# A change to a kernel

A Trainium2 kernel in raw Bass. Each change is traced through the code before it is run; then its result is given, and at the end why.

## The inputs

From the reference program:

~~~python
D_MODEL = 1024
BATCH = 1
SEQ = 256
DEPTH = 1
BRANCH_WIDTH = D_MODEL // 2
N_BRANCH = 3
ATT_HEADS = 4
ATT_HEAD_DIM = BRANCH_WIDTH // (2 * ATT_HEADS)
ATT_V_DIM = 2 * ATT_HEAD_DIM
ROPE_THETA = 10000.0
Q_BLOCK = 128
HY_WIDTH = BRANCH_WIDTH
HY_ORDER = 2
HY_SHORT = 3
HY_BANDS = 16
HY_EMB = 1 + 2 * HY_BANDS
HY_FILTER_HIDDEN = 64
HY_FAST_DECAY = 0.3
HY_SLOW_DECAY = 1.5
HY_TARGET = 1e-2
HY_SHIFT = 0.05
CF_WIDTH = BRANCH_WIDTH
CF_KERNEL = 31
Q_COLS = ATT_HEADS * 2 * ATT_HEAD_DIM
K_COLS = ATT_HEADS * 2 * ATT_HEAD_DIM
V_COLS = ATT_HEADS * ATT_V_DIM
HY_COLS = (HY_ORDER + 1) * HY_WIDTH
CF_COLS = 2 * CF_WIDTH
GATE_COLS = N_BRANCH * D_MODEL
IN_COLS = Q_COLS + K_COLS + V_COLS + HY_COLS + CF_COLS + GATE_COLS
N_EXPERTS = 32
TOP_K = 4
EXPERT_FF = D_MODEL
SWIGLU_LIMIT = 7.0
SWIGLU_ALPHA = 1.702
EPS = 1e-6
kernel_name = 'hybrid_parallel_diffattn_hyena_conformer_moe'
~~~

The reference program's inputs, by name, type and shape:

~~~text
x: float32 [1, 256, 1024]
c: float32 [1, 1024]
norm1_g: float32 [1, 1024]
norm2_g: float32 [1, 1024]
w_ada: float32 [1, 1024, 6144]
b_ada: float32 [1, 6144]
w_in: float32 [1, 1024, 7168]
b_in: float32 [1, 7168]
q_norm_g: float32 [1, 64]
k_norm_g: float32 [1, 64]
lam_q1: float32 [1, 64]
lam_k1: float32 [1, 64]
lam_q2: float32 [1, 64]
lam_k2: float32 [1, 64]
subln_g: float32 [1, 128]
hy_conv_w: float32 [1, 3, 1536]
hy_conv_b: float32 [1, 1536]
hf_w1: float32 [1, 33, 64]
hf_b1: float32 [1, 64]
hf_w2: float32 [1, 64, 64]
hf_b2: float32 [1, 64]
hf_w3: float32 [1, 64, 64]
hf_b3: float32 [1, 64]
hf_freq: float32 [1, 64]
hf_w4: float32 [1, 64, 2048]
hy_bias: float32 [1, 2, 512]
cf_dw_w: float32 [1, 31, 512]
cf_dw_b: float32 [1, 512]
cf_ln_g: float32 [1, 512]
cf_ln_b: float32 [1, 512]
w_branch: float32 [1, 3, 512, 1024]
w_out: float32 [1, 1024, 1024]
w_router: float32 [1, 1024, 32]
b_router: float32 [1, 32]
w_gu: float32 [1, 32, 1024, 2048]
b_gu: float32 [1, 32, 2048]
w_down: float32 [1, 32, 1024, 1024]
b_down: float32 [1, 32, 1024]
~~~

## The kernel

This version passes the check below. Parts that the changes do not touch are left out, as marked.

~~~python
import math
from contextlib import ExitStack
import numpy as np
import concourse.bass as bass
from concourse import mybir
P = 128
D = 1024
SEQ = 256
TT = SEQ // P
KT = D // P
W = 512
WT = W // P
HEADS, HD = 4, 64
# ... lines 14 to 17 left out
EXPERTS, TOPK, FF = 32, 4, 1024
EPS = 1e-6
LIMIT, ALPHA = 7.0, 1.702
LAM_INIT = 0.8 - 0.6 * math.exp(-0.3 * 0)
# ... lines 22 to 27 left out
PAIRS = EXPERTS // 2
# ... lines 29 to 38 left out
V_ADA, V_N1, V_BIN, V_SUB, V_DWB, V_LNG, V_LNB, V_C, V_HYB = 0, 16, 24, 68, 69, 73, 77, 81, 89
NET_Z = 2 * W
NET_W = NET_Z + SEQ
NET_B = NET_W + 3 * HF_HID
NET_COLS = NET_B + 4
# ... lines 44 to 56 stand in the diff
    jobs += [(f"hyT{g}{t}", "act") for g in range(3) for t in range(TT)]
    jobs += [(f"u0{m}", "dve") for m in (0, 2, 1, 3)] + [("q0", "dve"), ("q1", "dve"), ("mean", "dve")]
    jobs += [("inv00", "dve"), ("inv01", "dve"), ("var", "dve"), ("k0", "dve"), ("k1", "dve")]
    jobs += [(f"u1{m}", "dve") for m in (0, 2, 1, 3)] + [("v0", "dve"), ("v1", "dve")]
    jobs += [("inv10", "dve"), ("inv11", "dve"), ("gate0", "act"), ("zT0", "act"), ("zT1", "act")]
    jobs += [(f"qkT{j}{t}", "act") for j in range(2) for t in range(TT)]
    for h in range(HEADS + 2):
        if h < HEADS:
            jobs += [(f"score{h}{c}", "act") for c in range(2)]
        if h:
            jobs += [(f"gate{h}", "act")]
        if h > 1:
            jobs += [(f"o{h - 2}", "dve")]
        if 0 < h <= HEADS:
            jobs += [(f"aT{h - 1}", "act")]
    jobs += [("gate6", "act"), ("gate7", "act"), ("oT0", "act"), ("oT1", "act")]
    jobs += [(f"gate{i}", "act") for i in range(8, 12)]
    jobs += [(f"merge{n}{m}", "dve") for n in range(3) for m in range(4)]
    jobs += [(f"adab{i}", "act") for i in range(8)]
    jobs += [(f"out{t}{c}", "dve") for t in range(TT) for c in range(2)]
    jobs += [(f"h2T{t}{c}", "act") for t in range(TT) for c in range(2)]
    jobs += [("logits", "dve"), ("rank", "dve")]
    return jobs
JOBS = front_jobs()
JOB = {name: n for n, (name, _) in enumerate(JOBS)}
EMPTIED_BY = dict(JOBS)
ORDINAL = {}
for _e in ("act", "dve"):
    for _n, _name in enumerate(n for n, e in JOBS if e == _e):
        ORDINAL[_name] = _n + 1
CHUNKS = [("ada", i, f"ada{i}") for i in range(4)]
CHUNKS += [("in", CF_GATE, "cg1"), ("in", CF_VALUE, "ca1")]
CHUNKS += [("in", c, f"hy{2 * i + 1}") for i, c in enumerate(HY_CHUNKS)]
CHUNKS += [("in", 0, "q1"), ("in", 1, "k1"), ("in", 2, "v1")]
_gates = [("in", c, f"gate{2 * i + 1}") for i, c in enumerate(GATE_CHUNKS)]
# ... lines 92 to 98 stand in the diff
MISC = [(f"gather{i}", "act") for i in range(4)]
MISC += [("turn_a", "act"), ("hidT_a0", "act"), ("hidT_a1", "act")]
MISC += [(f"add_a{i}", "dve") for i in range(4)]
MISC += [("turn_b", "act"), ("hidT_b0", "act"), ("hidT_b1", "act")]
MISC += [(f"add_b{i}", "dve") for i in range(4)]
MISC_NO = {name: n for n, (name, _) in enumerate(MISC)}
MISC_BY = dict(MISC)
MISC_ORD = {}
MISC_COUNT = {}
for _e in ("act", "dve"):
    _names = [n for n, e in MISC if e == _e]
    MISC_COUNT[_e] = len(_names)
    for _n, _name in enumerate(_names):
# ... lines 112 to 114 left out
        self.eng, self.sem, self.n = eng, sem, 0
# ... lines 116 to 119 left out
    def wait(self, n=None):
        self.eng.wait_ge(self.sem, self.n if n is None else n)
class LoopSteps:
    def __init__(self, eng, sem, before):
        self.eng, self.sem, self.before, self.n = eng, sem, before, 0
# ... lines 125 to 127 left out
    def wait(self):
        self.eng.wait_ge(self.sem, self.before + self.n)
BODY_STEPS = 4
def build_layer(nc, a, out):
    ctx = ExitStack()
    with ctx:
        def sb(name, shape, dt=F32):
            return ctx.enter_context(nc.sbuf_tensor(f"{name}_sb", shape, dt))
        def sem(name):
            return ctx.enter_context(nc.semaphore(name))
        bank = [ctx.enter_context(nc.psum_tensor(f"bank{i}", [P, 512], F32)) for i in range(8)]
# ... lines 139 to 141 left out
        vec = sb("vec", [P, 3, P])
# ... lines 143 to 159 left out
        before = sb("before", [P, P])
# ... lines 161 to 177 left out
        dft_f = view(area_7, 0, [TT, 768])
        dft_i = view(area_7, 1536, [4, SEQ])
        gates = [view(area_7, 0, [KT, SEQ]), view(area_1, 0, [KT, SEQ]), view(area_1, 2048, [KT, SEQ])]
        w_router = view(area_7, 2048, [KT, EXPERTS])
        spectra = view(area_2, 0, [2, 5, W])
# ... lines 183 to 195 left out
        window = view(area_6, 512, [TT, W])
# ... lines 197 to 210 left out
        h2T = hT
        hidT = view(area_4, 0, [KT, P])
        y_s = view(area_4, 1024, [D])
# ... lines 214 to 217 left out
        turned = view(area_8, 512, [SEQ])
# ... lines 219 to 222 left out
        cond, cond_sig = small[:, 0:8], small[:, 8:16]
# ... lines 224 to 238 left out
        sub_gain = small[:, 210:211]
# ... lines 240 to 246 left out
        cond_rep = view(area_h, 1472, [KT, 32])
        mlp_y = view(area_h, 0, [4, SEQ])
        filter_net = area_1[:, 0:NET_COLS]
# ... lines 250 to 255 left out
        products_ready = sem("products_ready")
# ... lines 257 to 261 left out
        vec_landed = sem("vec_landed")
        mlp_landed = sem("mlp_landed")
        x_landed = sem("x_landed")
        x_again_landed = sem("x_again_landed")
        window_landed = sem("window_landed")
        dft_landed = sem("dft_landed")
        hyena_landed = sem("hyena_landed")
        attn_landed = sem("attn_landed")
        router_landed = sem("router_landed")
# ... lines 271 to 280 left out
        cond_ready = sem("cond_ready")
        xn_ready = sem("xn_ready")
# ... lines 283 to 287 left out
        sig_ready = sem("sig_ready")
# ... lines 289 to 313 left out
        gate_up_read = sem("gate_up_read")
        y_done = sem("y_done")
        y_read = sem("y_read")
        misc_done = sem("misc_done")
        misc_out = {"act": sem("misc_out_act"), "dve": sem("misc_out_dve")}
# ... lines 319 to 321 left out
        sigmoid_done = sem("sigmoid_done")
        hid_ready = sem("hid_ready")
# ... lines 324 to 330 stand in the diff
        def wait_chunk(eng, kind, i):
            n = CHUNK_NO[kind, i]
            eng.wait_ge(slot_landed[n % WEIGHT_SLOTS], 16 * (n // WEIGHT_SLOTS + 1))
        def wait_emptied(eng, name):
            eng.wait_ge(emptied[EMPTIED_BY[name]], ORDINAL[name])
        def open_bank(pe, name):
# ... lines 337 to 346 stand in the diff
            if kind == "in":
                return a["w_in"][0, :, i * W:(i + 1) * W].rearrange("(k p) m -> p k m", p=P)
            if kind == "branch":
                return a["w_branch"][0, i].rearrange("(k p) m -> p k m", p=P)
            return a["w_out"][0, i * W:(i + 1) * W, :].rearrange("(k p) m -> p k m", p=P)
        def slot_view(kind, i):
            cols = W if kind in ("ada", "in") else D
# ... lines 354 to 363 left out
        def moe_bank(name):
            return bank[6 + MISC_NO[name] % 2]
        def open_misc(pe, i, name):
            n = MISC_NO[name]
            prev = MISC[n - 2][0]
            by = MISC_BY[prev]
            body = 1 if n >= 2 else 0
            pe.wait_ge(misc_out[by], i * MISC_COUNT[by] + body * MISC_COUNT[by] + MISC_ORD[prev])
            return moe_bank(name)
# ... lines 373 to 375 left out
        def wait_misc_out(pe, i, name):
            by = MISC_BY[name]
            pe.wait_ge(misc_out[by], i * MISC_COUNT[by] + MISC_COUNT[by] + MISC_ORD[name])
# ... lines 379 to 386 stand in the diff
                    wait_freed(n - WEIGHT_SLOTS)
                sp.dma_start(slot_view(kind, i), chunk_source(kind, i))\
                    .then_inc(slot_landed[n % WEIGHT_SLOTS], 16)
            def wait_freed(n):
                user = CHUNKS[n][2]
                if isinstance(user, str):
                    sp.wait_ge(products_ready, JOB[user] + 1)
                else:
# ... lines 395 to 404 stand in the diff
            sp.dma_start(hy_bias, a["hy_bias"][0:1].to_broadcast([P, 2, W])).then_inc(hyena_landed, 16)
            for n in range(5, NF):
                load_chunk(n)
            def wait_used(i, b, c):
                if c < 7:
                    sp.wait_ge(weights_used, i * 20 + 10 * b + c + 1)
                elif c == 7:
                    sp.wait_ge(gate_up_done, i * 4 + 2 * b + 2)
                elif c < 11:
                    sp.wait_ge(weights_used, i * 20 + 10 * b + c)
                else:
                    sp.wait_ge(y_done, i * 4 + 2 * b + 2)
# ... lines 417 to 421 left out
            def load_moe(b, c, j):
# ... lines 423 to 430 left out
                sp.dma_start(dst, src).then_inc(moe_chunk_landed(b, c), 16)
            def load_bias(b, j):
                e0 = j * 4 + 2 * b
                sp.dma_start(bias[0:2, :], a["b_experts"][bass.ds(e0, 2), :]).then_inc(bias_landed, 16)
# ... lines 435 to 445 left out
            def one_pass(p, first=False):
                i0 = p * BODIES
                for c in range(AHEAD):
# ... lines 449 to 452 left out
                    elif c == WEIGHT_SLOTS:
                        sp.wait_ge(h2_ready, 2 * TT)
                    else:
                        sp.wait_ge(products_ready, JOB["logits"] + 1)
# ... lines 457 to 463 left out
            sp.wait_ge(flag_ready, 1)
# ... lines 465 to 468 left out
            for t in range(TT):
                if t == 0:
                    sp.wait_ge(out_ready, 1)
                sp.dma_start(out[0, t * P:(t + 1) * P, :], x[:, t, :]).then_inc(stored, 16)
            sp.wait_ge(stored, 16 * TT)
        @block.gpsimd
        def _(pool):
# ... lines 476 to 498 left out
            pool.wait_ge(products_ready, JOB["hyT21"] + 1)
            for t in range(TT):
                pool.dma_start(qkv[:, :, t, :], a["b_in"][0:1, 0:3 * W].rearrange("o (j m) -> o j m", m=W)
                               .to_broadcast([P, 3, W])).then_inc(attn_landed, 16)
            pool.dma_start(rope[:, :, :, :], a["rope"].rearrange("c (t p) m -> p c t m", p=P)).then_inc(attn_landed, 16)
            pool.dma_start(head_rows[:, :], a["head_rows"].to_broadcast([P, 6 * HD])).then_inc(attn_landed, 16)
            pool.wait_ge(products_ready, JOB["inv11"] + 1)
            pool.dma_start(w_router[:, :, :], a["w_router"][0].rearrange("(k p) m -> p k m", p=P)).then_inc(router_landed, 16)
            pool.dma_start(b_router[:, :], a["b_router"].to_broadcast([P, EXPERTS])).then_inc(router_landed, 16)
# ... lines 508 to 511 left out
            pool.wait_ge(products_ready, JOB["oT1"] + 1)
            pool.dma_start(x[:, :, :], a["x"][0].rearrange("(t p) m -> p t m", p=P)).then_inc(x_again_landed, 16)
            pool.dma_start(scratch, a["norm2_g"].to_broadcast([P, D])).then_inc(gain2_landed, 16)
        @block.tensor
        def _(pe):
            def job(name):
                return open_bank(pe, name)
# ... lines 519 to 521 left out
            pe.wait_ge(mlp_landed, 16)
            def ada(i):
                b = job(f"ada{i}")
                w = slot_view("ada", i)
                pe.wait_ge(cond_ready, 1)
                wait_chunk(pe, "ada", i)
                for k in range(KT):
                    g = k % 4
# ... lines 530 to 538 stand in the diff
                                        start=t == 0, stop=t == TT - 1)
                    end(ins)
            def mlp(n):
                b = job(f"mlp{n}")
# ... lines 543 to 545 left out
                for half in range(2):
                    ins = pe.matmul(b[half * HF_HID:(half + 1) * HF_HID, 0:SEQ], w, x_in, start=True, stop=True)
                end(ins)
            mlp(0)
# ... lines 550 to 556 stand in the diff
                for t in range(TT):
                    for o in range(2):
                        b = job(f"filter{o}{s}{t}")
# ... lines 560 to 571 stand in the diff
                    for t in range(TT):
                        c = (2 * i + kk) * P
# ... lines 574 to 581 stand in the diff
                for m in range(4):
                    c = 4 * i + m
                    ins = pe.matmul(b[:, c:c + 1], part[:, i, m * P:(m + 1) * P], mean_col[:, 0:1],
# ... lines 585 to 591 stand in the diff
                wait_chunk(pe, kind, i)
                for m in range(2):
                    for k in range(KT):
                        ins = pe.matmul(b[:, m * SEQ:(m + 1) * SEQ], w[:, k, (m0 + m) * P:(m0 + m + 1) * P],
                                        hT[:, k, :], start=k == 0, stop=k == KT - 1)
                end(ins)
            def token_major(name, i, t):
                b = job(name)
                w = slot_view("in", i)
                wait_chunk(pe, "in", i)
                for k in range(KT):
                    ins = pe.matmul(b[:, :], hT[:, k, t * P:(t + 1) * P], w[:, k, :],
                                    start=k == 0, stop=k == KT - 1)
                end(ins)
            wait_emptied(pe, "xT2")
            wait_emptied(pe, "xT3")
            for i in range(2):
                channel_major(f"cg{i}", "in", CF_GATE, 2 * i)
            for i in range(2):
                channel_major(f"ca{i}", "in", CF_VALUE, 2 * i)
# ... lines 612 to 618 stand in the diff
                    b = job(f"hyT{g}{t}")
                    for m in range(WT):
                        ins = pe.transpose(b[:, m * P:(m + 1) * P],
                                           hy_cv[:, g * WT + m, t * P:(t + 1) * P], ident[:, :])
                    end(ins)
            def to_frequency(o):
                for m in (0, 2, 1, 3):
                    b = job(f"u{o}{m}")
                    for t in range(TT):
                        ins = pe.matmul(b[:, :], dft_f[:, t, m * P:(m + 1) * P], hy[:, 0, t, :],
                                        start=t == 0, stop=t == TT - 1)
                    end(ins)
            def to_time(o):
                pe.wait_ge(spectra_mixed, 2 * o + 2)
                for t in range(TT):
                    b = job(f"inv{o}{t}")
# ... lines 635 to 642 left out
            b = job("mean")
# ... lines 644 to 754 left out
            for t in range(TT):
                for c in range(2):
                    b = job(f"out{t}{c}")
                    for k in range(KT):
                        w = slot_view("wout", k // WT)
                        ins = pe.matmul(b[:, :], merged[:, k, t * P:(t + 1) * P],
                                        w[:, k % WT, c * W:(c + 1) * W], start=k == 0, stop=k == KT - 1)
                    end(ins)
            for t in range(TT):
                for c in range(2):
                    b = job(f"h2T{t}{c}")
                    pe.wait_ge(h2_ready, 2 * t + c + 1)
                    for k in range(4):
# ... lines 768 to 780 stand in the diff
            pe.matmul(b[:, 0:EXPERTS], before[:, :], mask[:, 0, :], start=True, stop=True)
            pe.matmul(b[:, EXPERTS:2 * EXPERTS], before[:, :], mask[:, 1, :], start=True, stop=False)
            pe.matmul(b[:, EXPERTS:2 * EXPERTS], ones[:, :], mask[:, 0, :], start=False, stop=True)
            pe.matmul(b[:, 64:64 + EXPERTS], ones[:, :], mask[:, 0, :], start=True, stop=False)
            end(pe.matmul(b[:, 64:64 + EXPERTS], ones[:, :], mask[:, 1, :], start=False, stop=True))
            def misc_end(ins):
                ins.then_inc(misc_done, 1)
            def gather(i, g):
                o = open_misc(pe, i, f"gather{g}")
# ... lines 790 to 795 left out
                misc_end(ins)
            def gate_up(i, b, p):
                pe.wait_ge(bias_landed, i * 32 + 16 * (b + 1))
                pe.wait_ge(gate_up_read, i * 4 + 4 + 2 * b)
                for n in range(4):
                    ins = pe.matmul(bank[n][:, :], row_sel[:, :], bias[0:2, n * 512:(n + 1) * 512],
                                    start=True, stop=False, skip_group_check=True)
                if b == 0:
                    pe.wait_ge(member_ready, (i + p) * 2 + 2)
                    gather(i, 0)
                for k in range(KT):
                    if b == 0 and k % 2 == 0:
# ... lines 808 to 813 stand in the diff
                        for e in range(2):
                            r = slice(e * SLOTS, (e + 1) * SLOTS)
                            c = b * 2 * SLOTS + e * SLOTS
                            ins = pe.matmul(bank[n][r, :], xT[:, k, c:c + SLOTS],
                                            w[:, e, n * 512:(n + 1) * 512],
                                            start=False, stop=k == KT - 1, skip_group_check=True)
                        if k == KT - 1 and n in (2, 3):
                            ins.then_inc(gate_up_done, 1)
                    if k < KT - 1:
                        ins.then_inc(weights_used, 1)
            def turn(i, name, b, p):
                pe.wait_ge(weighted_ready, (i + p) * 2 + 2)
                o = open_misc(pe, i, name)
                for t in range(TT):
                    ins = pe.transpose(o[:, t * P:(t + 1) * P],
                                       weighted[:, t, 2 * b:2 * b + 2, :].rearrange("p e s -> p (e s)"),
                                       ident[:, :])
                misc_end(ins)
            def hidden_turn(i, name, b, half):
                o = open_misc(pe, i, name)
                pe.wait_ge(hid_ready, i * 4 + 2 * b + half + 1)
                for m in range(4):
# ... lines 836 to 847 stand in the diff
                        wait_misc_out(pe, i, f"hidT_{s}{ch // 2}")
                    w = moe_slot(b, 8 + ch).rearrange("p (e k m) -> p e k m", e=2, k=2)
                    for n in range(2):
                        for kk in range(2):
                            k = 2 * ch + kk
                            for e in range(2):
                                r = slice(e * SLOTS, (e + 1) * SLOTS)
                                ins = pe.matmul(bank[4 + n][r, :], hidT[:, k, e * SLOTS:(e + 1) * SLOTS],
                                                w[:, e, kk, n * 512:(n + 1) * 512],
                                                start=False, stop=k == KT - 1, skip_group_check=True)
                        if ch == 3:
# ... lines 859 to 888 stand in the diff
            with pe.If(over > SLOTS):
                with pe.Fori(1, PASSES) as p:
                    one_pass(p)
        @block.scalar
        def _(act):
# ... lines 894 to 896 left out
            def copy_out(name, dst, cols=None):
                b = product(act, name)
                out_of(name, act.activation(dst, b[:, 0:cols] if cols else b[:, :], ACT.Copy))
# ... lines 900 to 902 left out
            act.wait_ge(vec_landed, 16)
            act.activation(cond_sig, vec[:, 0, V_C:V_C + KT], ACT.Sigmoid).then_inc(sig_ready, 1)
# ... lines 905 to 909 left out
            copy_out("ada0", part[:, 0, :])
# ... lines 911 to 916 left out
            copy_out("ada1", part[:, 1, :])
            act.wait_ge(r_ready, 1)
# ... lines 919 to 928 stand in the diff
                act.activation(hT[:, 2 * i, :], b[:, 0:SEQ], ACT.Identity,
                               bias=shift1[:, 2 * i:2 * i + 1], scale=n1_gain[:, 2 * i:2 * i + 1])
# ... lines 931 to 936 stand in the diff
                b = product(act, f"cg{i}")
                for m in range(2):
                    c = 2 * i + m
                    bias = V_BIN + HY_T + WT + c
                    ins = act.activation(cf_cv[:, c, :], b[:, m * SEQ:(m + 1) * SEQ], ACT.Sigmoid,
                                         bias=vec[:, 0, bias:bias + 1])
                out_of("", ins)
            for i in range(6):
                b = product(act, f"hy{i}")
                for m in range(2):
                    c = 2 * i + m
                    ins = act.activation(hy_in[:, c, 1:SEQ + 1], b[:, m * SEQ:(m + 1) * SEQ], ACT.Identity,
                                         bias=vec[:, 0, V_BIN + c:V_BIN + c + 1])
                out_of("", ins)
            for j in range(5):
                copy_out(f"spectrum1{j}", spectra[:, 1, j, :])
            for g in range(3):
                for t in range(TT):
                    copy_out(f"hyT{g}{t}", hy[:, g, t, :])
            def gate_out(i):
                b = product(act, f"gate{i}")
                for m in range(2):
                    c = 2 * i + m
                    bias = V_BIN + HY_T + 2 * WT + c
                    ins = act.activation(gates[c // KT][:, c % KT, :], b[:, m * SEQ:(m + 1) * SEQ],
# ... lines 962 to 979 left out
            for h in range(HEADS + 2):
# ... lines 981 to 991 left out
                if 0 < h <= HEADS:
                    if h == 1:
                        act.wait_ge(br_cf_ready, 1)
                    if h > 2:
                        act.wait_ge(products_ready, JOB[f"o{h - 3}"] + 1)
                    b = product(act, f"aT{h - 1}")
# ... lines 998 to 1002 left out
            for i in range(2):
                b = product(act, f"oT{i}")
                out_of("", act.activation(br_at[:, 2 * i:2 * i + 2, :].rearrange("p m s -> p (m s)"), b[:, :],
                                          ACT.Copy, scale=sub_gain))
# ... lines 1007 to 1014 left out
            for i in range(8):
                copy_out(f"adab{i}", mod_half(i))
            for t in range(TT):
                root(6 + t, g2_rt[:, t:t + 1], g2_ms[:, t:t + 1])
            for t in range(TT):
                for c in range(2):
# ... lines 1021 to 1032 stand in the diff
            def body(i):
                for g in range(4):
                    misc_copy(i, f"gather{g}", xT[:, 2 * g:2 * g + 2, :].rearrange("p k s -> p (k s)"))
                for b, s in enumerate("ab"):
                    for half in range(2):
                        r = slice(half * 512, (half + 1) * 512)
                        act.wait_ge(gate_min, i * 4 + 2 * b + half + 1)
                        act.activation(sig_s[:, r], gate_s[:, r], ACT.Sigmoid, scale=ALPHA)\
                            .then_inc(sigmoid_done, 1)
                    misc_copy(i, f"turn_{s}", turned)
                    for half in range(2):
                        misc_copy(i, f"hidT_{s}{half}",
                                  hidT[:, 4 * half:4 * half + 4, :].rearrange("p k s -> p (k s)"))
# ... lines 1046 to 1055 left out
        def _(dve):
            step = Steps(dve, dve_step)
            emptied_here = Steps(dve, emptied["dve"])
            def inverse_root(n, ms, rt, r, t):
# ... lines 1060 to 1065 left out
                step.wait()
                step(dve.tensor_scalar(t, t, -0.5, 1.5, ALU.mult, ALU.add))
# ... lines 1068 to 1080 stand in the diff
                b = product(dve, f"mlp{n}")
                emptied_here(dve.tensor_scalar(y, b[:, 0:SEQ], hf_col[:, n:n + 1], hf_col[:, 3:4],
# ... lines 1083 to 1088 left out
                    step.wait()
                    step(dve.scalar_tensor_tensor(y, turns, -part_of_pi, y, ALU.mult, ALU.add))
# ... lines 1091 to 1096 stand in the diff
            step(dve.tensor_scalar(x_ms, x_ss, 1.0 / D, EPS, ALU.mult, ALU.add))
            step.wait()
            dve.sem_inc(sqrt_asked, 1)
            inverse_root(1, x_ms, x_rt, x_r, x_t)
            dve.sem_inc(r_ready, 1)
            dve.wait_ge(window_landed, 16)
            for s in range(2):
                for t in range(TT):
                    for o in range(2):
                        b = product(dve, f"filter{o}{s}{t}")
                        emptied_here(dve.tensor_tensor(filt[:, t, o, s, :], b[:, :], window[:, t, :], ALU.mult))
            half_taps = TAPS // 2
            dve.wait_ge(xn_ready, TT)
            step(dve.memset(cf_in[:, :, 0:half_taps], 0.0))
            step(dve.memset(cf_in[:, :, SEQ + half_taps:], 0.0))
            b = product(dve, "modcol")
            step(dve.tensor_tensor(shift1, b[:, 0:KT], vec[:, 0, V_ADA:V_ADA + KT], ALU.add))
            emptied_here(dve.tensor_tensor(n1_gain, b[:, KT:2 * KT], vec[:, 0, V_ADA + KT:V_ADA + 2 * KT], ALU.add))
            emptied_here.wait()
            dve.scalar_tensor_tensor(n1_gain, n1_gain, 1.0, vec[:, 0, V_N1:V_N1 + KT], ALU.add, ALU.mult)\
# ... lines 1117 to 1174 left out
            def mix(o):
                for half in range(2):
                    k_cos, k_sin, k_cos2 = ((0, 3, 2), (1, 4, 1))[half]
                    u_cos = product(dve, f"u{o}{half}")
                    if half == 0:
                        wait_emptied(dve, f"spectrum{o}4")
# ... lines 1181 to 1192 left out
                    dve.wait_ge(spectra_mixed, 2 * o + half + 1)
# ... lines 1194 to 1212 left out
            def norm_and_rotate(j):
# ... lines 1214 to 1223 left out
                dve.sem_inc(sqrt_asked, 1)
                inverse_root(3 + j, ms, rt, r, tmp)
                both = [P, GROUPS, HD]
                half = HD // 2
# ... lines 1228 to 1256 left out
            def conformer_scale():
# ... lines 1258 to 1260 left out
                dve.sem_inc(sqrt_asked, 1)
# ... lines 1262 to 1270 left out
            dve.sem_inc(conv_done, 1)
# ... lines 1272 to 1287 left out
            for m in range(WT):
                dve.tensor_scalar(br_cf[:, m, :], cf_cv[:, m, :], vec[:, 0, V_LNG + m:V_LNG + m + 1],
                                  vec[:, 0, V_LNB + m:V_LNB + m + 1], ALU.mult, ALU.add).then_inc(cf_scaled, 1)
# ... lines 1291 to 1360 left out
            dve.sem_inc(sqrt_asked, 1)
# ... lines 1362 to 1372 left out
            dve.sem_inc(o_ready, 1)
            dve.wait_ge(mod_bias_landed, 16)
            for i in range(8):
                wait_chunk(dve, "ada", 4 + i)
# ... lines 1377 to 1406 left out
            for t in range(TT):
                one = slice(t, t + 1)
                for c in range(2):
                    b = product(dve, f"out{t}{c}")
                    r = slice(c * W, (c + 1) * W)
# ... lines 1412 to 1422 left out
                dve.sem_inc(sqrt_asked, 1)
                inverse_root(6 + t, g2_ms[:, one], g2_rt[:, one], g2_r[:, one], g2_t[:, one])
                for c in range(2):
                    r = slice(c * W, (c + 1) * W)
# ... lines 1427 to 1430 left out
            b = product(dve, "logits")
            dve.wait_ge(router_landed, 32)
            emptied_here(dve.tensor_tensor(
# ... lines 1434 to 1439 stand in the diff
            for t in range(TT):
                step(dve.max_index(top_i[:, t, :], top[:, t, :], logit[:, t, :]))
                dve.tensor_scalar(top_s[:, t, 0:1], top[:, t, 0:1], -1.0, None, ALU.mult).then_inc(top_ready, 1)
# ... lines 1443 to 1445 left out
            one_hot = [P, TT, TOPK, EXPERTS]
            step(dve.tensor_tensor(chosen, expert_no[:, :].rearrange("p (a b e) -> p a b e", a=1, b=1)
                                   .to_broadcast(one_hot),
                                   top_f[:, :, 0:TOPK].rearrange("p t (k o) -> p t k o", o=1)
                                   .to_broadcast(one_hot), ALU.is_equal))
# ... lines 1451 to 1456 left out
            step(dve.tensor_tensor(top_w[:, :, :], top_w[:, :, :],
                                   top_s[:, :, 2:3].to_broadcast([P, TT, TOPK]), ALU.mult))
            step.wait()
            step(dve.tensor_tensor(chosen_w, chosen, top_w[:, :, :].rearrange("p t (k o) -> p t k o", o=1)
                                   .to_broadcast(one_hot), ALU.mult))
            step.wait()
            step(dve.tensor_reduce(comb[:, :, 0:EXPERTS], chosen_w.rearrange("p t k e -> p t e k"), AX_X, ALU.add))
            b = product(dve, "rank")
# ... lines 1465 to 1471 left out
            def members(j, call):
                shape = [P, 4, SLOTS]
                for t in range(TT):
                    p_of = pos[:, t, bass.ds(j * 4, 4)].rearrange("p (e o) -> p e o", o=1)
                    i_of = iota[:, :].rearrange("p (o s) -> p o s", o=1)
                    dve.tensor_tensor(member[:, t, :, :], i_of.to_broadcast(shape),
                                      p_of.to_broadcast(shape), ALU.is_equal).then_inc(member_ready, 1)
                dve.wait_ge(member_ready, call * 2)
                for t in range(TT):
                    c_of = comb[:, t, bass.ds(j * 4, 4)].rearrange("p (e o) -> p e o", o=1)
                    dve.tensor_tensor(weighted[:, t, :, :], member[:, t, :, :],
                                      c_of.to_broadcast(shape), ALU.mult).then_inc(weighted_ready, 1)
            def gate_up_half(i, b, half):
# ... lines 1485 to 1487 left out
                dve.tensor_scalar(gate_s[:, r], bank[half][:, :], LIMIT, None, ALU.min).then_inc(gate_min, 1)
                dve.tensor_scalar(up_s[:, r], bank[2 + half][:, :], LIMIT, -LIMIT, ALU.min, ALU.max)\
                    .then_inc(gate_up_read, 1)
            def hidden_half(i, b, half, done):
                r = slice(half * 512, (half + 1) * 512)
                n = 2 * b + half + 1
                dve.wait_ge(sigmoid_done, i * 4 + n)
                done(dve.tensor_tensor(gate_s[:, r], gate_s[:, r], sig_s[:, r], ALU.mult))
                done.wait()
                dve.wait_ge(gate_up_read, i * 4 + 4 + n)
                dve.scalar_tensor_tensor(hid[:, r], up_s[:, r], 1.0, gate_s[:, r], ALU.add, ALU.mult)\
                    .then_inc(hid_ready, 1)
            def add(i, s, n):
                name = f"add_{s}{n}"
                b = misc_product(dve, i, name)
                prev = MISC_ORD[f"add_{'b' if s == 'a' else 'a'}{n}"] + (0 if s == "a" else MISC_COUNT["dve"])
                dve.wait_ge(misc_out["dve"], i * MISC_COUNT["dve"] + prev)
                quarter = x[:, n // 2, (n % 2) * W:(n % 2 + 1) * W]
                dve.tensor_tensor(quarter, quarter, b[:, :], ALU.add).then_inc(misc_out["dve"], 1)
            def y_out(i, b):
                for n in range(2):
                    dve.wait_ge(y_done, i * 4 + 2 * b + n + 1)
                    r = slice(n * W, (n + 1) * W)
                    dve.tensor_tensor(y_s[:, r], bank[4 + n][:, :], g2[:, r], ALU.mult).then_inc(y_read, 1)
# ... lines 1512 to 1526 stand in the diff
                for n in range(4):
                    add(i, "b", n)
                assert done.n == BODY_STEPS
            def one_pass(p, first=False):
                if not first:
                    dve.tensor_scalar(pos[:, :, 0:EXPERTS], pos[:, :, 0:EXPERTS], -float(SLOTS), None, ALU.add)\
                        .then_inc(pass_step, 1)
                    dve.wait_ge(pass_step, p)
# ... lines 1535 to 1548 stand in the diff
            over = dve.value_load(flag[0:1, 0:1], min_val=0, max_val=SEQ)
            with dve.If(over > SLOTS):
                with dve.Fori(1, PASSES) as p:
                    one_pass(p)
            dve.wait_ge(misc_out["dve"], MISC_COUNT["dve"] * (BODIES + 1))
            dve.drain()
            dve.sem_inc(out_ready, 1)
    return nc
def shape_constants():
# ... lines 1558 to 1566 left out
    dft_f = np.concatenate([cos, sin_ny, cos_ny, sin[:, 0:P]], axis=1)
# ... lines 1568 to 1573 left out
    window = np.exp(-time * deltas[None, :]) + f32(0.05)
# ... lines 1575 to 1589 left out
def packed(inputs):
# ... lines 1591 to 1593 left out
    parts = [(0, V_ADA, b_ada[0, 0:2 * D]), (0, V_N1, v["norm1_g"]), (0, V_BIN, b_in[0, 3 * W:]),
# ... lines 1595 to 1629 left out
~~~

## The check

Each version is built for the chip and then run in the instruction-level simulator with its race detector on. The run must end, and the outputs must be finite and agree with the reference within bounds. A version can fail by a data race, a semaphore race, a deadlock, NaN or inf, wrong values, a read of memory that it has not written, or a refusal by the build. The simulator fills memory that was never written with NaN and refuses most reads of bytes that still belong to an earlier tile. The race detector takes semaphore waits and drains, with what follows from them, as order. Queue order serves between TensorE's matmuls and transposes, except in the row-tile case below; on another engine it does not order a compute instruction's write after an earlier compute instruction's read, whatever the distance. It also counts as data races, when nothing orders them, two engines on one PSUM bank and 32-partition quadrant, reads included; two matmuls from different row tiles of one tiling mode into one bank and quadrant; and two Pool instructions in which different Q7 cores both read or both write the same 16 partitions, the cores being counted from each operand's start partition. A wait on an engine's compute instruction covers its earlier compute instructions. Most reads of SBUF or PSUM bytes last written under another tensor's name are refused, padding included.

## Change 1, to the kernel above

~~~diff
--- before.py
+++ after.py
@@ -44,13 +44,13 @@
 PI_A, PI_B, PI_C = 6.28125, 0.0019350051879882812, 3.0199159819e-07
 ROUND = 12582912.0
 HY_CHUNKS, CF_GATE, CF_VALUE, QKV_CHUNKS, GATE_CHUNKS = (3, 4, 5), 7, 6, (0, 1, 2), range(8, 14)
+FIRST_BANK = 1
 def front_jobs():
-    jobs = [("mlp0", "dve"), ("mlp1", "dve"), ("ada0", "act"), ("mlp2", "dve"), ("ada1", "act")]
+    jobs = [("mlp0", "dve"), ("mlp1", "dve"), ("ada0", "act"), ("mlp2", "dve")]
     jobs += [(f"filter{o}{s}{t}", "dve") for s in range(2) for t in range(TT) for o in range(2)]
-    jobs += [("ada2", "act")]
-    jobs += [(f"spectrum0{j}", "act") for j in range(5)]
-    jobs += [("ada3", "act")]
-    jobs += [("xT0", "act"), ("xT2", "act"), ("modcol", "dve"), ("xT1", "dve"), ("xT3", "dve")]
+    jobs += [("ada1", "act"), ("spectrum00", "act"), ("spectrum01", "act"), ("ada2", "act")]
+    jobs += [("spectrum02", "act"), ("ada3", "act"), ("spectrum03", "act"), ("xT0", "act"), ("modcol", "dve")]
+    jobs += [("xT1", "dve"), ("xT2", "act"), ("xT3", "dve"), ("spectrum04", "act")]
     jobs += [("cg0", "act"), ("cg1", "act"), ("ca0", "dve"), ("ca1", "dve")]
     jobs += [(f"hy{i}", "act") for i in range(6)]
     jobs += [(f"spectrum1{j}", "act") for j in range(5)]
@@ -92,7 +92,7 @@
 _ada = [("ada", 4 + i, i + 1) for i in range(8)]
 _branch = [("branch", n, f"merge{n}3") for n in range(3)]
 CHUNKS += _gates[0:4] + _ada[0:2] + _gates[4:5] + _ada[2:4] + _gates[5:6] + _ada[4:6]
-CHUNKS += _branch[0:1] + _ada[6:7] + _branch[1:2] + _ada[7:8] + _branch[2:3]
+CHUNKS += _branch[0:1] + _ada[6:8] + _branch[1:3]
 CHUNKS += [("wout", i, "out11") for i in range(2)]
 CHUNK_NO = {(kind, i): n for n, (kind, i, _) in enumerate(CHUNKS)}
 NF = len(CHUNKS)
@@ -324,7 +324,6 @@
         member_ready = sem("member_ready")
         weighted_ready = sem("weighted_ready")
         moe_step = sem("moe_step")
-        moe_primed = sem("moe_primed")
         pass_step = sem("pass_step")
         def slot_of(kind, i):
             return ring[:, CHUNK_NO[kind, i] % WEIGHT_SLOTS, :]
@@ -337,10 +336,10 @@
             n = JOB[name]
             if n >= 8:
                 wait_emptied(pe, JOBS[n - 8][0])
-            return bank[n % 8]
+            return bank[(n + FIRST_BANK) % 8]
         def product(eng, name):
             eng.wait_ge(products_ready, JOB[name] + 1)
-            return bank[JOB[name] % 8]
+            return bank[(JOB[name] + FIRST_BANK) % 8]
         def chunk_source(kind, i):
             if kind == "ada":
                 return a["w_ada"][0, :, i * W:(i + 1) * W].rearrange("(k p) m -> p k m", p=P)
@@ -379,8 +378,8 @@
         block = ctx.enter_context(nc.Block())
         @block.sync
         def _(sp):
+            sp.dma_start(filter_net, a["filter_net"]).then_inc(mlp_landed, 16)
             sp.dma_start(vec[:, :, :], a["columns"].rearrange("p (i j) -> p i j", j=P)).then_inc(vec_landed, 16)
-            sp.dma_start(filter_net, a["filter_net"]).then_inc(mlp_landed, 16)
             def load_chunk(n):
                 kind, i, _ = CHUNKS[n]
                 if n >= WEIGHT_SLOTS:
@@ -395,10 +394,10 @@
                     sp.wait_ge(ada_summed, user)
             load_chunk(0)
             sp.dma_start(x[:, :, :], a["x"][0].rearrange("(t p) m -> p t m", p=P)).then_inc(x_landed, 16)
+            sp.dma_start(window, a["window"].rearrange("(t p) m -> p t m", p=P)).then_inc(window_landed, 16)
             load_chunk(1)
-            sp.dma_start(window, a["window"].rearrange("(t p) m -> p t m", p=P)).then_inc(window_landed, 16)
+            sp.dma_start(dft_f, a["dft_f"].rearrange("(t p) m -> p t m", p=P)).then_inc(dft_landed, 16)
             load_chunk(2)
-            sp.dma_start(dft_f, a["dft_f"].rearrange("(t p) m -> p t m", p=P)).then_inc(dft_landed, 16)
             load_chunk(3)
             load_chunk(4)
             sp.dma_start(dft_i, a["dft_i"].rearrange("(t p) m -> p t m", p=P)).then_inc(hyena_landed, 16)
@@ -530,9 +529,10 @@
                     ins = pe.matmul(b[32 * g:32 * g + 32, :], cond_rep[:, k, :], w[:, k, :],
                                     start=k < 4, stop=k >= 4, skip_group_check=True)
                 end(ins)
-            def spectrum(o):
+            def spectrum(o, first, last):
                 parts = [(0, 0), (P, 0), (512, 0), (640, 1), (384, 1)]
-                for j, (col, s) in enumerate(parts):
+                for j in range(first, last):
+                    col, s = parts[j]
                     b = job(f"spectrum{o}{j}")
                     for t in range(TT):
                         ins = pe.matmul(b[:, :], dft_f[:, t, col:col + P], filt[:, t, o, s, :],
@@ -550,7 +550,6 @@
             mlp(1)
             ada(0)
             mlp(2)
-            ada(1)
             pe.wait_ge(sin_done, 3)
             pe.wait_ge(w4_summed, 1)
             for s in range(2):
@@ -560,12 +559,14 @@
                         r = slice(o * HF_HID, (o + 1) * HF_HID)
                         end(pe.matmul(b[:, :], mlp_y[r, 3, t * P:(t + 1) * P], w4s[r, s, :],
                                       start=True, stop=True))
-            ada(2)
+            ada(1)
             pe.wait_ge(dft_landed, 16)
             wait_emptied(pe, "filter011")
-            spectrum(0)
+            spectrum(0, 0, 2)
+            ada(2)
+            spectrum(0, 2, 3)
             ada(3)
-            pe.wait_ge(xn_ready, TT)
+            spectrum(0, 3, 4)
             def turn_x(i):
                 b = job(f"xT{i}")
                 for kk in range(2):
@@ -574,8 +575,8 @@
                         ins = pe.transpose(b[:, (kk * TT + t) * P:(kk * TT + t + 1) * P],
                                            x_n[:, t, c:c + P], ident[:, :])
                 end(ins)
+            pe.wait_ge(xn_ready, TT)
             turn_x(0)
-            turn_x(2)
             b = job("modcol")
             for i in range(4):
                 wait_emptied(pe, f"ada{i}")
@@ -585,7 +586,9 @@
                                     start=True, stop=True)
             end(ins)
             turn_x(1)
+            turn_x(2)
             turn_x(3)
+            spectrum(0, 4, 5)
             def channel_major(name, kind, i, m0):
                 b = job(name)
                 w = slot_view(kind, i)
@@ -612,7 +615,7 @@
             for i in range(6):
                 channel_major(f"hy{i}", "in", HY_CHUNKS[i // 2], 2 * (i % 2))
             wait_emptied(pe, "filter111")
-            spectrum(1)
+            spectrum(1, 0, 5)
             for g in range(3):
                 pe.wait_ge(hy_conv_done, WT * (g + 1))
                 for t in range(TT):
@@ -768,13 +771,14 @@
                         ins = pe.transpose(b[:, k * P:(k + 1) * P], h2[:, t, c * W + k * P:c * W + (k + 1) * P],
                                            ident[:, :])
                     end(ins)
-            b = job("logits")
-            pe.wait_ge(router_landed, 32)
-            for t in range(TT):
-                wait_emptied(pe, f"h2T{t}1")
-                for k in range(KT):
-                    ins = pe.matmul(b[:, t * EXPERTS:(t + 1) * EXPERTS], h2T[:, k, t * P:(t + 1) * P],
-                                    w_router[:, k, :], start=k == 0, stop=k == KT - 1)
+                b = job("logits")
+                if t == 0:
+                    pe.wait_ge(router_landed, 32)
+                for c in range(2):
+                    wait_emptied(pe, f"h2T{t}{c}")
+                    for k in range(4 * c, 4 * c + 4):
+                        ins = pe.matmul(b[:, t * EXPERTS:(t + 1) * EXPERTS], h2T[:, k, t * P:(t + 1) * P],
+                                        w_router[:, k, :], start=k == 0, stop=k == KT - 1)
             end(ins)
             b = job("rank")
             pe.wait_ge(mask_ready, 1)
@@ -808,6 +812,10 @@
                         if k // 2 < 3:
                             gather(i, k // 2 + 1)
                         wait_misc_out(pe, i, f"gather{k // 2}")
+                    if b == 1 and 1 <= k <= 4:
+                        scatter(i, "a", 0, k - 1)
+                    if k == 6:
+                        turn(i, f"turn_{'ab'[b]}", b, p)
                     wait_moe_chunk(pe, i, b, k)
                     w = moe_slot(b, k).rearrange("p (e m) -> p e m", e=2)
                     for n in (0, 2, 1, 3):
@@ -836,12 +844,13 @@
                     c = 2 * P * (2 * half + m // 2) + m % 2
                     ins = pe.transpose(o[:, m * P:(m + 1) * P], hid[:, c:c + 2 * P - 1:2], ident[:, :])
                 misc_end(ins)
-            def down(i, b, s):
+            def down_bias(i, b):
                 pe.wait_ge(y_read, i * 4 + 4 + 2 * b)
                 for n in range(2):
                     ins = pe.matmul(bank[4 + n][:, :], row_sel[:, :], bias[0:2, (4 + n) * 512:(5 + n) * 512],
                                     start=True, stop=False, skip_group_check=True)
                 ins.then_inc(bias_used, 1)
+            def down(i, b, s):
                 for ch in range(4):
                     wait_moe_chunk(pe, i, b, 8 + ch)
                     if ch % 2 == 0:
@@ -859,30 +868,25 @@
                             ins.then_inc(y_done, 1)
                     if ch < 3:
                         ins.then_inc(weights_used, 1)
-            def scatter(i, s, b):
-                pe.wait_ge(y_read, i * 4 + 4 + 2 * b + 2)
-                for t in range(TT):
-                    for c in range(2):
-                        o = open_misc(pe, i, f"add_{s}{2 * t + c}")
-                        misc_end(pe.matmul(o[:, :], turned[:, t * P:(t + 1) * P], y_s[:, c * W:(c + 1) * W],
-                                           start=True, stop=True))
+            def scatter(i, s, b, n):
+                if n == 0:
+                    pe.wait_ge(y_read, i * 4 + 4 + 2 * b + 2)
+                t, c = n // 2, n % 2
+                o = open_misc(pe, i, f"add_{s}{n}")
+                misc_end(pe.matmul(o[:, :], turned[:, t * P:(t + 1) * P], y_s[:, c * W:(c + 1) * W],
+                                   start=True, stop=True))
             def body(i, p):
-                gate_up(i, 0, p)
-                turn(i, "turn_a", 0, p)
-                hidden_turn(i, "hidT_a0", 0, 0)
-                hidden_turn(i, "hidT_a1", 0, 1)
-                down(i, 0, "a")
-                gate_up(i, 1, p)
-                scatter(i, "a", 0)
-                turn(i, "turn_b", 1, p)
-                hidden_turn(i, "hidT_b0", 1, 0)
-                hidden_turn(i, "hidT_b1", 1, 1)
-                down(i, 1, "b")
-                scatter(i, "b", 1)
+                for b, s in enumerate("ab"):
+                    gate_up(i, b, p)
+                    down_bias(i, b)
+                    for half in range(2):
+                        hidden_turn(i, f"hidT_{s}{half}", b, half)
+                    down(i, b, s)
+                for n in range(4):
+                    scatter(i, "b", 1, n)
             def one_pass(p):
                 with pe.Fori(0, BODIES) as j:
                     body(p * BODIES + j, p)
-            pe.wait_ge(moe_primed, 2)
             one_pass(0)
             pe.wait_ge(flag_ready, 1)
             over = pe.value_load(flag[0:1, 0:1], min_val=0, max_val=SEQ)
@@ -919,10 +923,12 @@
             act.wait_ge(x_squared, TT)
             for t in range(TT):
                 act.activation(x_n[:, t, :], x[:, t, :], ACT.Copy, scale=x_r[:, t:t + 1]).then_inc(xn_ready, 1)
+            copy_out("spectrum00", spectra[:, 0, 0, :])
+            copy_out("spectrum01", spectra[:, 0, 1, :])
             copy_out("ada2", part[:, 2, :])
-            for j in range(5):
-                copy_out(f"spectrum0{j}", spectra[:, 0, j, :])
+            copy_out("spectrum02", spectra[:, 0, 2, :])
             copy_out("ada3", part[:, 3, :])
+            copy_out("spectrum03", spectra[:, 0, 3, :])
             act.wait_ge(modcol_ready, 1)
             for i in (0, 2):
                 b = product(act, f"xT{i}")
@@ -931,6 +937,7 @@
                 out_of("", act.activation(hT[:, 2 * i + 1, :], b[:, SEQ:2 * SEQ], ACT.Identity,
                                           bias=shift1[:, 2 * i + 1:2 * i + 2],
                                           scale=n1_gain[:, 2 * i + 1:2 * i + 2]))
+            copy_out("spectrum04", spectra[:, 0, 4, :])
             act.wait_ge(products_ready, JOB["modcol"] + 1)
             act.wait_ge(pads_zeroed, 1)
             for i in range(2):
@@ -1021,12 +1028,11 @@
                     b = product(act, f"h2T{t}{c}")
                     out_of("", act.activation(h2T[:, 4 * c:4 * c + 4, t * P:(t + 1) * P],
                                               b[:, :].rearrange("p (k s) -> p k s", k=4), ACT.Copy))
+            act.sem_inc(misc_out["act"], MISC_COUNT["act"])
             act.wait_ge(top_ready, TT)
             for t in range(TT):
                 act.activation(top_w[:, t, :], top[:, t, 0:TOPK], ACT.Exp, bias=top_s[:, t, 0:1],
                                accum_out=top_s[:, t, 1:2]).then_inc(top_exp, 1)
-            act.sem_inc(misc_out["act"], MISC_COUNT["act"])
-            act.sem_inc(moe_primed, 1)
             def misc_copy(i, name, dst):
                 b = misc_product(act, i, name)
                 act.activation(dst, b[:, 0:dst.shape[1]], ACT.Copy).then_inc(misc_out["act"], 1)
@@ -1068,13 +1074,6 @@
                 step.wait()
                 step(dve.tensor_tensor(r, r, t, ALU.mult))
                 step.wait()
-            dve.wait_ge(vec_landed, 16)
-            dve.wait_ge(sig_ready, 1)
-            step(dve.tensor_tensor(cond, vec[:, 0, V_C:V_C + KT], cond_sig, ALU.mult))
-            step.wait()
-            dve.tensor_copy(cond_rep[:, :, :], cond.rearrange("p (k o) -> p k o", o=1).to_broadcast([P, KT, 32]))\
-                .then_inc(cond_ready, 1)
-            step(dve.tensor_scalar(sub_gain, vec[:, 0, V_SUB:V_SUB + 1], 1.0 - LAM_INIT, None, ALU.mult))
             dve.wait_ge(mlp_landed, 16)
             y, turns = mlp_y[:, 0, :], mlp_y[:, 1, :]
             for n in range(3):
@@ -1091,6 +1090,13 @@
                 step.wait()
                 dve.tensor_scalar(y, y, 3.1415925, -3.1415925, ALU.min, ALU.max).then_inc(sin_asked, 1)
                 if n == 0:
+                    dve.wait_ge(vec_landed, 16)
+                    dve.wait_ge(sig_ready, 1)
+                    step(dve.tensor_tensor(cond, vec[:, 0, V_C:V_C + KT], cond_sig, ALU.mult))
+                    step.wait()
+                    dve.tensor_copy(cond_rep[:, :, :], cond.rearrange("p (k o) -> p k o", o=1)
+                                    .to_broadcast([P, KT, 32])).then_inc(cond_ready, 1)
+                    step(dve.tensor_scalar(sub_gain, vec[:, 0, V_SUB:V_SUB + 1], 1.0 - LAM_INIT, None, ALU.mult))
                     step(dve.tensor_tensor(w4s[:, 0, :], w4[:, 0, :], w4[:, 1, :], ALU.add))
                     dve.tensor_tensor(w4s[:, 1, :], w4[:, 0, :], w4[:, 1, :], ALU.subtract).then_inc(w4_summed, 1)
             dve.wait_ge(x_squared, TT)
@@ -1434,6 +1440,9 @@
                 logit[:, :, :], b[:, 0:TT * EXPERTS].rearrange("p (t e) -> p t e", t=TT),
                 b_router[:, :].rearrange("p (o e) -> p o e", o=1).to_broadcast([P, TT, EXPERTS]), ALU.add))
             emptied_here.wait()
+            dve.sem_inc(gate_up_read, 4)
+            dve.sem_inc(misc_out["dve"], MISC_COUNT["dve"])
+            dve.sem_inc(y_read, 4)
             for t in range(TT):
                 step(dve.max(top[:, t, :], logit[:, t, :]))
             step.wait()
@@ -1512,15 +1521,13 @@
             def body(i, j, p):
                 done = LoopSteps(dve, moe_step, i * BODY_STEPS)
                 for b in range(2):
+                    if b:
+                        for n in range(4):
+                            add(i, "a", n)
                     for half in range(2):
                         gate_up_half(i, b, half)
-                    hidden_half(i, b, 0, done)
+                        hidden_half(i, b, half, done)
                     if b:
-                        add(i, "a", 0)
-                    hidden_half(i, b, 1, done)
-                    if b:
-                        for n in range(1, 4):
-                            add(i, "a", n)
                         dve.wait_ge(misc_done, i * len(MISC) + MISC_NO["turn_b"] + 1)
                         members(j + 1, i + p + 2)
                     y_out(i, b)
@@ -1535,14 +1542,10 @@
                     dve.wait_ge(misc_done, p * (BODIES * len(MISC)))
                 members(0, p * (BODIES + 1) + 1)
                 if first:
-                    b = bank[JOB["rank"] % 8]
+                    b = product(dve, "rank")
                     emptied_here(dve.tensor_reduce(most, b[:, 64:64 + EXPERTS], AX_X, ALU.max))
                     emptied_here.wait()
                     dve.tensor_copy(flag[:, :], most).then_inc(flag_ready, 1)
-                    dve.sem_inc(misc_out["dve"], MISC_COUNT["dve"])
-                    dve.sem_inc(gate_up_read, 4)
-                    dve.sem_inc(y_read, 4)
-                    dve.sem_inc(moe_primed, 1)
                 with dve.Fori(0, BODIES) as j:
                     body(p * BODIES + j, j, p)
             one_pass(0, first=True)
~~~

### Trace

1. Hunks in diff order.
- `FIRST_BANK = 1`; `front_jobs` reorders ada, spectrum0 and xT jobs.
- `CHUNKS`: both last ada chunks precede branch 1 and 2.
- `moe_primed` is deleted.
- `open_bank`/`product`: bank becomes `(n + FIRST_BANK) % 8`.
- sync: `filter_net` loads before `vec`; `window` and `dft_f` load earlier.
- tensor: `spectrum(o, first, last)`; ada, spectrum and turn_x are reissued in a new order.
- tensor: logits matmuls move into the h2T loop, per t and c.
- tensor: `turn` at k == 6 and `scatter` a at k 1 to 4 move inside `gate_up`; `down_bias` is split off; the `moe_primed` wait is gone.
- scalar: spectrum copies are reordered; the `misc_out["act"]` priming moves ahead of the `top_ready` wait.
- vector: the cond block moves into n == 0; `gate_up_read`, `misc_out["dve"]` and `y_read` are primed after logits; the body is reordered; the `most` reduce uses `product(dve, "rank")`.

2. Front order. TensorE issues mlp0, mlp1, ada0, mlp2, eight filters, ada1, spectrum00, 01, ada2, 02, ada3, 03, xT0, modcol, xT1, xT2, xT3, spectrum04. That equals the job list. Scalar empties ada0, ada1, 00, 01, ada2, 02, ada3, 03, xT0, xT2, 04, which equals the act ordinals. Vector has modcol, then xT1 and xT3. Counts and ordinals agree.

3. Can the front deadlock? modcol is job 20 and waits for job 12 (ada1). xT3 is 23 and waits for 15 (ada2). spectrum04 is 24 and waits for 16 (spectrum02). Each is emptied before scalar reaches `modcol_ready`. modcol also waits for ada3, which precedes that wait. No cycle. `mix` still has `wait_emptied(dve, f"spectrum{o}4")`, so the late spectrum04 is covered.

4. Cond block. Vector does it after the mlp0 product. It needs `vec_landed` and `sig_ready`, which scalar gives at its start. TensorE reaches ada0 only after mlp1, and mlp1 does not need cond. `cond_rep` is 256 floats at 1472, past the 1024 floats of `mlp_y`. Closed.

5. Chunk order. branch0 is chunk 24, ada10 and ada11 are 25 and 26, branch1 and branch2 are 27 and 28. Waits are computed from `CHUNK_NO`. `WEIGHT_SLOTS` is left out, so the exact freed pairs cannot be formed. With four or more slots, chunk 27 waits for at most chunk 23, an ada user; the printed lines show no cycle.

6. Bank numbers at the end of the front. Jobs accumulate: 4, 12 after filters, 16, 21, 25, 29 after cg/ca, 35 after hy, 40, 46 after hyT, 53 after mean, 58, 64 after v1, 69, 73 after qkT. The head loop adds 8 scores, 5 gates, 4 o and 4 aT: 94. Then 98, 102, 114 after merges, 122 after adab. So out is 122 to 125, h2T 126 to 129, logits 130, rank 131. Banks: out 3, 4, 5, 6; h2T 7, 0, 1, 2; logits 3; rank 4.

7. Split logits. `job("logits")` runs twice and waits for out00 both times. Between the calls h2T10 and h2T11 go to banks 1 and 2, not 3. t = 0 finishes k 0 to 7 with its stop before t = 1 starts. The Trainium skill's page on PSUM says a `first_mm` clears bits, not data, so the closed t = 0 columns survive. One `end(ins)` follows the loop, after h2T11, so the product count stays in order.

8. Are banks 0 to 3 free for `gate_up(0, 0)`? Banks 0, 1, 2 held h2T01, h2T10, h2T11, and TensorE passed `wait_emptied(pe, f"h2T{t}{c}")` for all four. Bank 3 held logits; `gate_up_read` gets 4 after `emptied_here.wait()` on that read, and TensorE waits for `i * 4 + 4 + 2 * b` = 4. Closed.

9. Misc banks. gather0 takes bank 6, last read as out11 by vector; its wait is on add_b2, `misc_out["dve"]` >= 7, met by the primed 8 after the logits read. gather1 takes bank 7, h2T00, whose emptying was awaited. gather2 and turn_a follow scalar copies, with the act count primed after the h2T copies. Closed.

10. Banks 4 and 5 for `down_bias(0, 0)`. Its only wait is `pe.wait_ge(y_read, i * 4 + 4 + 2 * b)` = 4. The priming `dve.sem_inc(y_read, 4)` now stands before top-k and before the rank product is read. Bank 5 held out10, already read. Bank 4 holds rank. Does anything else order the rank reads before this write?

11. Vector's order: the first use of rank (lines 1465 to 1471 are left out), then `members(0, 1)`, then under `if first:` `b = product(dve, "rank")` and `emptied_here(dve.tensor_reduce(most, b[:, 64:64 + EXPERTS], AX_X, ALU.max))`. So bank 4 is read again after `members`.

12. TensorE waits before `down_bias(0, 0)`: `bias_landed`; `gate_up_read` 4; `member_ready` 2 from the first two `members` ops; `wait_misc_out` for gather0 to 3, scalar copies fed by `misc_done`; weight chunks; and in `turn` at k == 6 `weighted_ready` 2 from the last two `members` ops. A wait covers an instruction and its earlier ones. The reduce comes after every one of those vector instructions, so none covers it.

13. Could a later vector result reach TensorE another way? `hid_ready` is waited for in `hidden_turn`, after `down_bias`. `flag_ready`, which follows the reduce, is waited for after `one_pass(0)`. `bias_landed` and weight chunks come through sync, whose printed one-pass conditions are `h2_ready` and the logits product, with body reuse driven by `weights_used`, `gate_up_done` and `y_done`. The scalar sigmoid chain is not awaited before `down_bias` either: turn_a only opens a misc bank. The deleted `moe_primed` increment stood after the reduce and was the edge that covered it.

14. The write is `pe.matmul(bank[4 + n][:, :], row_sel, ...)` with n = 0: all 128 partitions of bank 4, columns 64 to 95 included. The reduce reads the same bank in all quadrants. The Trainium skill's PSUM page asks for a semaphore guard per bank and quadrant. Vector read and TensorE write are unordered.

15. Rest of the body. scatter a needs `y_read` 6, given by `y_out(0, 0)`; vector adds a0 to a3 before reading gate_up b = 1, and the scatters sit at k 1 to 4 of that gate_up. Bank order is gathers, turn_a, hidT_a, add_a, turn_b, as in `MISC`. turn_b waits for add_a2, which vector does first. `members(j + 1)` waits for turn_b. No cycle.

16. Weighing. The front and the body order close, and banks 0 to 3, 6 and 7 are covered. The early `y_read` priming leaves the `most` reduce on bank 4 unordered against the first down bias matmul, whatever the timing, since the detector goes by order. Eight matmul rounds probably separate them in time, so values would likely be right. The forecast is a data race on PSUM bank 4.

Verdict before the run: it fails with a data race (chance of passing: 7 in 100).

### Result

The version failed with a data race.

~~~text
PsumBankConflict: PSUM bank conflict (core 0): PE WRITE(bank4) and the earlier DVE READ(bank4) both use PSUM bank 4, partitions 0-31, and nothing orders them: the earlier instruction is DVE instruction #537 and engine PE is only synchronized with DVE instructions through #536.
Prior Instruction I-4053 : DVE TensorReduce wait:S[products_ready]>=132 out=[dt.float32@small_sb_set+206:[[256, 128], [1, 1]]] in=[dt.float32@bank4_set+64:[[512, 128], [1, 32]]] op=AluOpType.max axis=AxisListType.X  update:S[emptied_by_dve]++1
Current Instruction I-1948 :  PE Matmult wait:S[y_read]>=R[PE_tmp_1815] out=[dt.float32@bank4_set:[[512, 128], [1, 512]]] in=[dt.float32@area_6_sb_set+2048:[[3072, 2], [1, 512]], dt.float32@row_sel_sb_set:[[128, 2], [1, 128]]] start_tensor_calc=True stop_tensor_calc=False tile_size=(32, 128) tile_position=(0, 0) 
~~~

## Trying a fix

Steps 10 to 14 found it: DVE #537 is the `most` reduce, #536 the last instruction TensorE has waited for, and `y_read` = 4 admits the bank 4 write. The priming must follow `emptied_here.wait()` after that reduce; moving it alone keeps the other early starts.

~~~diff
--- before.py
+++ after.py
@@ -1443,5 +1443,4 @@
             dve.sem_inc(gate_up_read, 4)
             dve.sem_inc(misc_out["dve"], MISC_COUNT["dve"])
-            dve.sem_inc(y_read, 4)
             for t in range(TT):
                 step(dve.max(top[:, t, :], logit[:, t, :]))
@@ -1546,4 +1545,5 @@
                     emptied_here(dve.tensor_reduce(most, b[:, 64:64 + EXPERTS], AX_X, ALU.max))
                     emptied_here.wait()
+                    dve.sem_inc(y_read, 4)
                     dve.tensor_copy(flag[:, :], most).then_inc(flag_ready, 1)
                 with dve.Fori(0, BODIES) as j:
~~~

`down_bias(0, 0)` can pass `y_read` 4 only after the wait on the reduce, so every rank read precedes the bank 4 write. The count stays 4, and neither `members` nor the reduce needs `down_bias`, so no cycle forms. `gate_up_read` and `misc_out` guard banks already emptied at logits. The remaining risk lies in the reordered expert loop, which the run had barely entered; its printed waits appear to close. Chance of passing: 88 in 100.

The patched version passed the check.

The run confirms that `y_read` primed behind the reduce's wait orders bank 4, and that no other fault stops this version in the simulator; it was not run on a chip. The patch cures the fault. It gives up only the early `y_read` priming: the first `down_bias` now waits for the `most` reduce. The other early primings and the new bank order stay; none was tested alone.

## Why change 1 failed

The deciding rule stands in the check: two engines on one PSUM bank and quadrant need an order, reads included. Before the change `rank` was in bank 3, and `y_read`, `gate_up_read`, `misc_out["dve"]` and `moe_primed` were all raised by VectorE after the reduce and its wait; `down` also wrote its bias after `hid_ready`.

On a chip, the Trainium skill's PSUM page says a simultaneous read and TensorE write raises `PSUM_COLLISION` and spoils data. TensorE still has the turn and the k = 6 and 7 matmuls to issue after `weighted_ready`, so overlap is unlikely, though nothing forbids it; not run.

The trace in hindsight. The forecast was right; step 12, which finds the newest vector work that TensorE has awaited, decides it, and the job and bank count of step 6 holds.

Step 13 is false in "was the edge that covered it": the late primings of `y_read`, `gate_up_read` and `misc_out["dve"]` and the `hid_ready` wait ahead of `down` also covered the reduce. Step 16's "Eight matmul rounds probably separate them" is an estimate of time that no wait supports: the reduce follows the `weighted` operations, and only rounds k = 6 and 7, two, are sure to come after `weighted_ready`.

Step 5 rested on the left-out `WEIGHT_SLOTS`. The patched version's pass settles the doubts on chunk order, the split logits and the reordered body for the simulator only.

To carry over. When a semaphore priming is moved earlier, a wait is removed, a product gets another bank, or a PSUM write is moved ahead of a wait, list every earlier access of that bank and quadrant by another engine, late second reads included, and find what orders each of them before the write, such as a wait issued before it.
